# A change to a kernel

A Trainium2 kernel in Tile for eight cores. Each change is traced through the code before it is run; then its result is given, and at the end why.

## The inputs

From the reference program:

~~~python
D_MODEL = 1024
BATCH = 1
SEQ = 256
DEPTH = 2
N_MIXERS = 2
SB_HEADS = 16
SB_HEAD_DIM = D_MODEL // SB_HEADS
Q_BLOCK = 128
D_RNN = (D_MODEL * 5) // 4
LRU_BLOCKS = 10
LRU_BLOCK_W = D_RNN // LRU_BLOCKS
CONV_W = 4
LRU_C = 8.0
D_FF = ((8 * D_MODEL // 3 + 127) // 128) * 128
N_SUB = 3
MACARON_W = 0.5
EPS = 1e-6
N_SB_LAYERS = (DEPTH + 1) // 2
N_LRU_LAYERS = DEPTH // 2
kernel_name = "hybrid_stickbreak_rglru_macaron_adaln"
_drawn_inputs = setup_float32
def setup_float32(seed: int = 0) -> dict:
    key = jax.random.key(0)
    ks = jax.random.split(key, 24)
    D = D_MODEL
    f32 = jnp.float32
    nrm = lambda k, shape, s: jax.random.normal(k, shape, f32) * s
    x = nrm(ks[0], (BATCH, SEQ, D), 1.0)
    c = nrm(ks[1], (BATCH, D), 1.0)
    mod_w = nrm(ks[2], (DEPTH, D, N_SUB * 3 * D), 0.2 * D ** -0.5)
    mod_b = nrm(ks[3], (DEPTH, N_SUB * 3 * D), 0.05)
    norm_g = 1.0 + nrm(ks[4], (DEPTH, N_SUB, D), 0.02)
    ffn_w_gu = nrm(ks[5], (DEPTH, 2, D, 2 * D_FF), D ** -0.5)
    ffn_w_down = nrm(ks[6], (DEPTH, 2, D_FF, D), D_FF ** -0.5)
    sb_w_qkv = nrm(ks[7], (N_SB_LAYERS, D, 3 * D), D ** -0.5)
    sb_w_o = nrm(ks[8], (N_SB_LAYERS, D, D), D ** -0.5)
    lru_w_in = nrm(ks[9], (N_LRU_LAYERS, D, 2 * D_RNN), D ** -0.5)
    lru_conv_w = nrm(ks[10], (N_LRU_LAYERS, CONV_W, D_RNN), CONV_W ** -0.5)
    lru_conv_b = nrm(ks[11], (N_LRU_LAYERS, D_RNN), 0.02)
    lru_w_r = nrm(ks[12], (N_LRU_LAYERS, LRU_BLOCKS, LRU_BLOCK_W, LRU_BLOCK_W), LRU_BLOCK_W ** -0.5)
    lru_b_r = nrm(ks[13], (N_LRU_LAYERS, D_RNN), 0.1)
    lru_w_i = nrm(ks[14], (N_LRU_LAYERS, LRU_BLOCKS, LRU_BLOCK_W, LRU_BLOCK_W), LRU_BLOCK_W ** -0.5)
    lru_b_i = nrm(ks[15], (N_LRU_LAYERS, D_RNN), 0.1)
    a_c = jax.random.uniform(ks[16], (N_LRU_LAYERS, D_RNN), f32, 0.9, 0.999)
    a0 = a_c ** (1.0 / LRU_C)
    lru_lambda = jnp.log(a0) - jnp.log1p(-a0)
    lru_w_out = nrm(ks[17], (N_LRU_LAYERS, D_RNN, D), D_RNN ** -0.5)
    final_norm_g = 1.0 + nrm(ks[18], (D,), 0.02)
    return {"x": x, "c": c, "mod_w": mod_w, "mod_b": mod_b, "norm_g": norm_g,
            "ffn_w_gu": ffn_w_gu, "ffn_w_down": ffn_w_down,
            "sb_w_qkv": sb_w_qkv, "sb_w_o": sb_w_o,
            "lru_w_in": lru_w_in, "lru_conv_w": lru_conv_w, "lru_conv_b": lru_conv_b,
            "lru_w_r": lru_w_r, "lru_b_r": lru_b_r, "lru_w_i": lru_w_i, "lru_b_i": lru_b_i,
            "lru_lambda": lru_lambda, "lru_w_out": lru_w_out, "final_norm_g": final_norm_g}
def setup_float32(seed=0):
    import zlib
    import numpy as np
    out = dict(_drawn_inputs(seed))
    spreads = {}
    factors = {'lru_b_r': 8.0, 'lru_b_i': 3.405, 'final_norm_g': 2.909}
    for name, (base, spread) in spreads.items():
        noise = np.random.default_rng([zlib.crc32(name.encode()), seed]).standard_normal(out[name].shape)
        drawn = base * np.exp(spread * noise) if base else spread * noise
        out[name] = __import__('jax').numpy.asarray(drawn.astype(out[name].dtype))
    for name, factor in factors.items():
        out[name] = (out[name] * factor).astype(out[name].dtype)
    return out
def setup_inputs():
    return {k: jnp.asarray(v).astype(jnp.bfloat16) for k, v in setup_float32(0).items()}
~~~

## The kernel

This version passes the check below. Parts that the changes do not touch are left out, as marked.

~~~python
import numpy as np
import ml_dtypes
import concourse.bass as bass
from concourse import mybir
F32 = mybir.dt.float32
BF16 = mybir.dt.bfloat16
I32 = mybir.dt.int32
ACT = mybir.ActivationFunctionType
ALU = mybir.AluOpType
EN = mybir.EngineType
DEPTH = 4
SEED = 0.677
CF = (0.5, 1.0, 0.5, 0.25, 1.0, 0.25)
D = 1024
DFF = 2816
FS = 352
DRNN = 1280
EPS = 1e-6
SHARD8 = ("core_a", "core_b", "hbm")
def input_shard_spec():
    return {
        "ffn_w_down": (None, None, SHARD8, None),
        "sb_w_o": (None, SHARD8, None),
    }
def kernel(tc, ins, outs):
# ... lines 26 to 28 left out
    MTS = [(0, 128), (128, 128), (256, 96)]
# ... lines 30 to 42 left out
    own_d = nc.inline_tensor((own * 0.5).astype(np.float32), name="own_tab")
    import contextlib
    st = contextlib.ExitStack()
    with st:
        const = st.enter_context(tc.sbuf_pool(name="const", bufs=1))
# ... lines 48 to 50 left out
        work = st.enter_context(tc.sbuf_pool(name="work", bufs=2))
        ps = st.enter_context(tc.psum_pool(name="psgu", bufs=4))
        psy = st.enter_context(tc.psum_pool(name="psy", bufs=2))
        pss = st.enter_context(tc.psum_pool(name="pss", bufs=2))
        st.enter_context(tc.manual_schedule(engines={EN.PE, EN.Activation, EN.DVE, EN.Pool, EN.SP}))
        mbuf = [xp.tile([128, 8, 3], F32, name=f"mbuf{j}") for j in range(6)]
        hb = [[xp.tile([128, 9 if h == 0 else 8, 8, 16], BF16, name=f"hb{j}_{h}") for h in range(2)] for j in range(6)]
        rb = [[xp.tile([128, 128], F32, name=f"rb{j}_{h}") for h in range(2)] for j in range(6)]
        yb = [[xp.tile([128, D], BF16, name=f"yb{j}_{h}") for h in range(2)] for j in range(6)]
        fb = [xp.tile([128, D], BF16, name=f"fb{h}") for h in range(2)]
        shared = [t[:] for t in mbuf + fb] + [t[:] for g in (hb, rb, yb) for r in g for t in r]
        s1 = const.tile([128, 128], BF16, name="s1")
        s2 = const.tile([128, 128], BF16, name="s2")
        cs = const.tile([8, 128], BF16, name="cs")
        cstt = const.tile([128, 304], BF16, name="cstt")
        xs = const.tile([32, D], BF16, name="xs")
        x2 = ins["x"][0]
        mb = ins["mod_b"].rearrange("l (n p) -> (l n) p", p=128)
        nc.sync.dma_start(out=cs[:], in_=ins["c"].rearrange("o (c p) -> (o c) p", p=128))
        nc.scalar.dma_start(out=cstt[:], in_=cst_d[:])
        pid = nc.sync.partition_id()
        pida = nc.scalar.partition_id()
        b0 = (pid * 5) // 4
        for h in range(2):
            nc.scalar.dma_start(out=xs[16 * h:16 * h + 16, :], in_=x2[bass.ds(pida * 16 + 128 * h, 16), :])
        nc.scalar.dma_start(out=s1[:], in_=mb[0:128, :])
        nc.scalar.dma_start(out=s2[0:16, :], in_=mb[128:144, :])
        nc.scalar.dma_start(out=s2[16:64, :], in_=ins["norm_g"].rearrange("l s (c p) -> (l s c) p", p=128))
        nc.scalar.dma_start(out=s2[64:72, :], in_=ins["final_norm_g"].rearrange("(c p) -> c p", p=128))
        ident = cstt[:, 0:128]
        maskb = cstt[:, 128:256]
        sel = cstt[:, 256:272]
        epsc = cstt[:, 272:304]
        inflight = []
        def wload(dst, src):
            i = nc.sync.dma_start(out=dst, in_=src)
            if len(inflight) >= DEPTH:
                tc.add_manual_dep(i.ins, inflight[-DEPTH].ins.name,
                                  mybir.DependencyInfo(mybir.DependencyClass.Sync, mybir.DependencyReason.DATA), reason="throttle")
            inflight.append(i)
        modw = {}
        def load_mod(j, n=4):
            t = wm.tile([128, 8, 384], BF16, name="modw")
            src = ins["mod_w"][j // 3].rearrange("(kc p) n -> p kc n", p=128)
            k = 8 // n
            for a in range(n):
                wload(t[:, k * a:k * a + k, :], src[:, k * a:k * a + k, bass.ds(pid * 384 + (j % 3) * 3072, 384)])
            modw[j] = t
        wgu, wd = {}, {}
        def load_gu(f):
            t = wp.tile([128, 8, 2, FS], BF16, name=f"wgu{f % 3}")
            src = ins["ffn_w_gu"][f // 2, f % 2].rearrange("(kc p) (two n) -> p kc two n", p=128, two=2)
            for a in range(4):
                for two in range(2):
                    wload(t[:, 2 * a:2 * a + 2, two, :], src[:, 2 * a:2 * a + 2, two, bass.ds(pid * FS, FS)])
            wgu[f] = t
        def load_d(f):
            t = wp.tile([128, 3, D], BF16, name=f"wd{f % 3}")
            src = ins["ffn_w_down"][f // 2, f % 2]
            for k, n in ((0, 128), (1, 128), (2, 96)):
                wload(t[0:n, k, :], src[128 * k:128 * k + n, :])
            wd[f] = t
        load_mod(0, 2)
        load_gu(0)
        load_d(0)
        load_mod(1)
        wqkv = wp.tile([128, 8, 3, 128], BF16, name="wqkv")
        src = ins["sb_w_qkv"][0].rearrange("(kc p) (three n) -> p kc three n", p=128, three=3)
        for t3 in range(3):
            wload(wqkv[:, :, t3, :], src[:, :, t3, bass.ds(pid * 128, 128)])
        wo = wp.tile([128, D], BF16, name="wo")
        wload(wo[:], ins["sb_w_o"][0])
        load_mod(2)
        load_gu(1)
        load_d(1)
        load_mod(3)
        load_gu(2)
        load_d(2)
        load_mod(4)
        for nm, r0 in (("lru_conv_b", 80), ("lru_b_r", 82), ("lru_b_i", 84), ("lru_lambda", 86)):
            wload(s2[r0:r0 + 2, :], ins[nm].rearrange("o (n p) -> (o n) p", p=128)[bass.ds(b0, 2), :])
        cw = ins["lru_conv_w"][0].rearrange("w (n p) -> w n p", p=128)
        for tap in range(4):
            wload(s2[72 + 2 * tap:74 + 2 * tap, :], cw[tap, bass.ds(b0, 2), :])
        ownt = const.tile([128, 2], F32, name="ownt")
        wload(ownt[:], own_d[:][:, bass.ds(b0, 2)])
        win = wp.tile([128, 8, 2, 256], BF16, name="win")
        src = ins["lru_w_in"][0].rearrange("(kc p) (two n) -> p kc two n", p=128, two=2)
        for two in (1, 0):
            for a in range(2):
                wload(win[:, 4 * a:4 * a + 4, two, :], src[:, 4 * a:4 * a + 4, two, bass.ds(b0 * 128, 256)])
        wri = wp.tile([128, 2, 2, 128], BF16, name="wri")
        for a, nm in enumerate(("lru_w_r", "lru_w_i")):
            wload(wri[:, a, :, :], ins[nm][0].rearrange("n k j -> k n j")[:, bass.ds(b0, 2), :])
        wout = wp.tile([128, 2, D], BF16, name="wout")
        src = ins["lru_w_out"][0].rearrange("(n p) d -> p n d", p=128)
        for n in range(2):
            wload(wout[:, n, :], src[:, bass.ds(b0 + n, 1), :].rearrange("p o d -> p (o d)"))
        load_mod(5)
        load_gu(3)
        load_d(3)
        ones = const.tile([128, 128], BF16, name="ones")
        nc.vector.memset(ones[:], 1.0)
        zeros = const.tile([128, 256], F32, name="zeros")
        nc.gpsimd.memset(zeros[:], 0.0)
        kT = const.tile([128, 256], BF16, name="kT")
        vpad = [const.tile([128, 4, 64], BF16, name=f"vpad{h}") for h in range(2)]
        qpad = [const.tile([128, 2, 128], BF16, name=f"qpad{h}") for h in range(2)]
        xbt = const.tile([128, 2, 3 + 256], BF16, name="xbt")
        for j in range(6):
            nc.gpsimd.memset(hb[j][0][:, 8, :, :], 0.0)
        for h in range(2):
            nc.gpsimd.memset(vpad[h][:], 0.0)
            nc.gpsimd.memset(qpad[h][:], 0.0)
        nc.gpsimd.memset(xbt[:, :, 0:3], 0.0)
        Qt = [[const.tile([128, 257], F32, name=f"Q{h}{hd}") for hd in range(2)] for h in range(2)]
        for h in range(2):
            for hd in range(2):
                nc.gpsimd.memset(Qt[h][hd][:, 128 * h + 128:128 * h + 129], 1.0)
        hsc = [const.tile([128, 2, 128], F32, name=f"hsc{h}") for h in range(2)]
        lp = const.tile([128, 16], F32, name="lp")
        diag = const.tile([128, 4, 2, 128], BF16, name="diag")
        cps = pss.tile([128, 8], BF16, name="s")
        nc.tensor.transpose(cps[:], cs[:], ident[0:8, 0:8])
        cT = const.tile([128, 8], BF16, name="cT")
        nc.scalar.activation(cT[:], cps[:], ACT.Silu)
        X = [const.tile([128, 8, 16], F32, name=f"X{h}") for h in range(2)]
        xps = ps.tile([128, 8, 32], BF16, name="gu")
        for c in range(8):
            nc.tensor.transpose(xps[:, c, :], xs[:, 128 * c:128 * c + 128], ident[0:32, 0:32])
        for h in range(2):
            nc.vector.tensor_copy(X[h][:], xps[:, :, 16 * h:16 * h + 16])
        modb = const.tile([128, 144], F32, name="modb")
        p1 = pss.tile([128, 128], BF16, name="s")
        nc.tensor.transpose(p1[:], s1[:], ident)
        nc.vector.tensor_copy(modb[:, 0:128], p1[:])
        p2 = pss.tile([128, 72], BF16, name="s")
        nc.tensor.transpose(p2[:], s2[0:72, :], ident[0:72, 0:72])
        nc.vector.tensor_copy(modb[:, 128:144], p2[:, 0:16])
        ng = const.tile([128, 56], F32, name="ng")
        nc.vector.tensor_scalar(ng[:], p2[:, 16:72], 32.0, None, ALU.mult)
        with tc.collective(replica_groups=groups, shared_outs=shared, sems=48) as cc:
            sems = list(cc.sems)
            V = {}
            XA = {}
            prm = {}
            S = {}
            def bc(ap):
                return ap.unsqueeze(2).to_broadcast([128, 8, 16])
            def mod_mm(j):
                mp = pss.tile([128, 3], F32, name="s")
                t = modw[j]
                for m in range(3):
                    for kc in range(8):
                        nc.tensor.matmul(mp[:, m:m + 1], lhsT=t[:, kc, 128 * m:128 * m + 128],
                                         rhs=cT[:, kc:kc + 1], start=(kc == 0), stop=(kc == 7))
                mine = work.tile([128, 3], F32, name="modmine")
                nc.vector.tensor_copy(mine[:], mp[:])
                inc = cc.remote_dma_broadcast_einops(mbuf[j][:], mine[:], remote_sem=sems[j], repeat="R p f -> S p R f")
                cc.wait_inc(sems[j], inc, acquire=[mbuf[j][:]])
            def mod_fin(j):
                v = const.tile([128, 24], F32, name=f"V{j}")
                nc.vector.tensor_tensor(v[:], mbuf[j][:].rearrange("p r f -> p (r f)"), modb[:, 24 * j:24 * j + 24], op=ALU.add)
                A = const.tile([128, 8], F32, name=f"A{j}")
                nc.vector.scalar_tensor_tensor(A[:], v[:, 8:16], 1.0, ng[:, 8 * j:8 * j + 8], op0=ALU.add, op1=ALU.mult)
                nc.vector.tensor_copy(hb[j][0][:, 8, :, 0], v[:, 0:8])
                G = const.tile([128, 8], F32, name=f"G{j}")
                cf = CF[j]
                nc.vector.tensor_scalar(G[:], v[:, 16:24], 1.0, cf, ALU.add, ALU.mult)
                V[j] = (A[:], G[:])
                if j > 0:
                    GA = const.tile([128, 8], F32, name=f"GA{j}")
                    nc.vector.tensor_tensor(GA[:], V[j - 1][1], A[:], op=ALU.mult)
                    V[j] = (A[:], G[:], GA[:])
            def pre_xa(j, h):
                t = work.tile([128, 8, 16], F32, name="xa")
                nc.vector.tensor_tensor(t[:], X[h][:], bc(V[j][0]), op=ALU.mult)
                XA[j, h] = t
            def hsend(j, h, hs):
                dst = hb[j][h]
                sem = sems[6 + 2 * j + h]
                inc = cc.remote_dma_broadcast_einops(dst[:, 0:8].rearrange("p r c t -> p r (c t)"), hs[:].rearrange("p c t -> p (c t)"),
                                                     remote_sem=sem, repeat="R p f -> S p R f")
                cc.wait_inc(sem, inc, acquire=[dst[:, 0:8]])
            def first_send(h):
                hs = work.tile([128, 8, 16], BF16, name="hs")
                nc.vector.tensor_tensor(hs[:], X[h][:], bc(V[0][0]), op=ALU.mult)
                hsend(0, h, hs)
            def recv(j, h):
                src = yb[j][h]
                sp = pss.tile([128, 8, 16], F32, name="s")
                for c in range(8):
                    nc.tensor.matmul(sp[:, c, :], lhsT=src[:, 128 * c:128 * c + 128], rhs=sel, start=True, stop=True)
                if j < 5:
                    u2 = work.tile([128, 8, 16], F32, name="u2")
                    nc.vector.tensor_tensor(u2[:], sp[:], bc(V[j + 1][2]), op=ALU.mult)
                    hs = work.tile([128, 8, 16], BF16, name="hs")
                    nc.vector.tensor_tensor(hs[:], u2[:], XA[j + 1, h][:], op=ALU.add)
                    hsend(j + 1, h, hs)
                u = work.tile([128, 8, 16], F32, name="u")
                nc.vector.tensor_tensor(u[:], sp[:], bc(V[j][1]), op=ALU.mult)
                nc.vector.tensor_tensor(X[h][:], X[h][:], u[:], op=ALU.add)
            def rsqrt(out, sp, shape):
                k = 2.0 ** -65 * SEED
                r0 = work.tile(shape, F32, name="r0")
                a = work.tile(shape, F32, name="ra")
                p = work.tile(shape, F32, name="rp")
                nc.vector.tensor_scalar(r0[:].bitcast(I32), sp.bitcast(I32), 1, -1, ALU.arith_shift_right, ALU.bitwise_xor)
                nc.vector.scalar_tensor_tensor(a[:], r0[:], -k, r0[:], op0=ALU.mult, op1=ALU.mult)
                nc.vector.scalar_tensor_tensor(a[:], a[:], -k, sp, op0=ALU.mult, op1=ALU.mult)
                nc.vector.tensor_scalar(p[:], a[:], -0.375 * k, 1.25 * k, ALU.mult, ALU.add)
                nc.vector.tensor_tensor(p[:], p[:], a[:], op=ALU.mult)
                nc.vector.scalar_tensor_tensor(out, p[:], -1.875 * k, r0[:], op0=ALU.add, op1=ALU.mult)
            def stat_mm(j, h):
                sq = work.tile([128, 8, 16], BF16, name="sq")
                nc.scalar.activation(sq[:], X[h][:], ACT.Square)
                sp = pss.tile([128, 16], F32, name="s")
                nc.tensor.matmul(sp[:], lhsT=ones[:], rhs=epsc[:, 0:16], start=True, stop=False)
                nc.tensor.matmul(sp[:], lhsT=ones[:], rhs=epsc[:, 16:32], start=False, stop=False)
                for c in range(8):
                    nc.tensor.matmul(sp[:], lhsT=ones[:], rhs=sq[:, c, :], start=False, stop=(c == 7))
                S["st", h] = sp
            def stat_send(j, h):
                R = work.tile([128, 16], F32, name="R")
                rsqrt(R[:], S["st", h][:], [128, 16])
                dst = rb[j][h]
                sem = sems[18 + 2 * j + h]
                inc = cc.remote_dma_broadcast_einops(dst[:].rearrange("p (r t) -> p r t", r=8), R[:], remote_sem=sem, repeat="R p f -> S p R f")
                cc.wait_inc(sem, inc, acquire=[dst[:]])
            def down_mm(h, kts, which, last):
                if ("yp", h) not in S:
                    S["yp", h] = [psy.tile([128, 512], F32, name="y") for n in range(2)]
                for i in which:
                    for n in range(2):
                        l, r = kts[i]
                        nc.tensor.matmul(S["yp", h][n][:], lhsT=l, rhs=r[:, 512 * n:512 * n + 512], start=(i == 0), stop=(i == last))
            def y_send(j, h):
                yp = S.pop(("yp", h))
                ysb = work.tile([128, D], BF16, name="ysb")
                nc.scalar.copy(ysb[:, 0:512], yp[0][:])
                nc.vector.tensor_copy(ysb[:, 512:1024], yp[1][:])
                dst = yb[j][h]
                sem = sems[30 + 2 * j + h]
                inc = cc.remote_dma_broadcast_einops(dst[:], ysb[:], remote_sem=sem, rearrange="R (S t) d -> S (R t) d", sizes={"t": 16})
                cc.wait_inc(sem, inc, acquire=[dst[:]])
            def mv(j, h, kc):
                return hb[j][h][:, :, kc, :]
            def wid(h):
                return 144 if h == 0 else 128
            def rbc(j, h, n):
                return rb[j][h][:].unsqueeze(1).to_broadcast([128, n, 128])
            def gu_mm(j, h, f, i):
                m0, msz = MTS[i]
                gp = ps.tile([128, 2, 144], F32, name="gu")
                for two in range(2):
                    for kc in range(8):
                        nc.tensor.matmul(gp[0:msz, two, 0:wid(h)], lhsT=wgu[f][:, kc, two, m0:m0 + msz], rhs=mv(j, h, kc),
                                         start=(kc == 0), stop=(kc == 7))
                S["gp", h, i] = gp
            def gu_post(j, h, f, i):
                m0, msz = MTS[i]
                gp = S["gp", h, i]
                if i == 0:
                    S["act", h] = work.tile([128, 3, 128], BF16, name="act")
                if h == 0:
                    bt = work.tile([128, 2], F32, name=f"bgu{i}")
                    nc.vector.tensor_copy(bt[0:msz], gp[0:msz, :, 128])
                    S["bgu", i] = bt
                bt = S["bgu", i]
                g2 = work.tile([128, 2, 128], F32, name="gur")
                nc.vector.tensor_tensor(g2[0:msz], gp[0:msz, :, 0:128], rbc(j, h, 2)[0:msz], op=ALU.mult)
                sg = work.tile([128, 128], F32, name="sg")
                if j not in (3, 5):
                    nc.scalar.activation(sg[0:msz, :], g2[0:msz, 0], ACT.Silu, bias=bt[0:msz, 0:1])
                else:
                    if h == 0:
                        hbt = work.tile([128, 1], F32, name=f"hbt{i}")
                        nc.vector.tensor_scalar(hbt[0:msz], bt[0:msz, 0:1], 0.5, None, ALU.mult)
                        S["hbt", i] = hbt
                    th = work.tile([128, 128], F32, name="sth")
                    nc.scalar.activation(th[0:msz, :], g2[0:msz, 0], ACT.Tanh, bias=S["hbt", i][0:msz, 0:1], scale=0.5)
                    nc.scalar.activation(g2[0:msz, 0], g2[0:msz, 0], ACT.Identity, bias=bt[0:msz, 0:1])
                    nc.vector.scalar_tensor_tensor(sg[0:msz, :], th[0:msz, :], 1.0, g2[0:msz, 0], op0=ALU.add, op1=ALU.mult)
                nc.vector.scalar_tensor_tensor(S["act", h][0:msz, i, :], g2[0:msz, 1], bt[0:msz, 1:2], sg[0:msz, :], op0=ALU.add, op1=ALU.mult)
            def ffn_down(j, h, f, which):
                act = S["act", h]
                down_mm(h, [(act[0:msz, i, :], wd[f][0:msz, i, :]) for i, (m0, msz) in enumerate(MTS)], which, 2)
            def ffn_events(j, f):
                return [
                    (0.0, lambda h: gu_mm(j, h, f, 0)),
                    (1.0, lambda h: gu_mm(j, h, f, 1)),
                    (1.1, lambda h: gu_post(j, h, f, 0)),
                    (2.1, lambda h: gu_mm(j, h, f, 2)),
                    (2.2, lambda h: gu_post(j, h, f, 1)),
                    (3.2, lambda h: gu_post(j, h, f, 2)),
                    (3.4, lambda h: ffn_down(j, h, f, (0, 1))),
                    (4.4, lambda h: ffn_down(j, h, f, (2,))),
                    (4.9, lambda h: y_send(j, h)),
                ]
            def qkv_mm(j, h):
                qk = ps.tile([128, 2, 144], F32, name="gu")
                vp = ps.tile([128, 144], F32, name="gu")
                for t3, dst in ((0, qk[:, 0]), (1, qk[:, 1]), (2, vp)):
                    for kc in range(8):
                        nc.tensor.matmul(dst[:, 0:wid(h)], lhsT=wqkv[:, kc, t3, :], rhs=mv(j, h, kc), start=(kc == 0), stop=(kc == 7))
                S["qk", h] = qk, vp
            def qkv_post(j, h):
                qk, vp = S["qk", h]
                if h == 0:
                    bt = work.tile([128, 3], F32, name="bqkv")
# ... lines 361 to 364 left out
                g2 = work.tile([128, 2, 128], F32, name="gur")
# ... lines 366 to 369 left out
                vs = work.tile([128, 128], F32, name="sg")
                nc.vector.tensor_tensor(vs[:], vp[:, 0:128], rb[j][h][:], op=ALU.mult)
                vt = work.tile([128, 128], BF16, name="vt")
                nc.scalar.activation(vt[:], vs[:], ACT.Identity, bias=bt[:, 2:3])
                S["vt", h] = vt
            def z_mm(j, h):
                L = 128 * (h + 1)
                for hd in range(2):
                    zp = ps.tile([128, 256], F32, name="gu")
                    if h == 1:
                        nc.tensor.matmul(zp[:, 0:128], lhsT=qpad[h][:, hd, :], rhs=kT[:, 0:128], start=True, stop=True)
                    nc.tensor.matmul(zp[:, L - 128:L], lhsT=qpad[h][:, hd, :], rhs=kT[:, L - 128:L], start=True, stop=False)
                    nc.tensor.matmul(zp[:, L - 128:L], lhsT=ident, rhs=maskb, start=False, stop=True)
                    S["z", h, hd] = zp
            def stick(j, h):
                L = 128 * (h + 1)
                ths = []
                for hd in range(2):
                    th = work.tile([128, 256], F32, name="th")
                    nc.scalar.activation(th[:, 0:L], S["z", h, hd][:, 0:L], ACT.Tanh, scale=1.0 / 16.0)
                    ths.append(th)
                for hd in range(2):
                    th = ths[hd]
                    nc.vector.tensor_scalar(th[:, 0:L], th[:, 0:L], -0.5, 0.5, ALU.mult, ALU.add)
                    Q = Qt[h][hd]
                    nc.vector.tensor_tensor_scan(Q[:, 0:L][:, ::-1], th[:, 0:L][:, ::-1], zeros[:, 0:L], 1.0, op0=ALU.mult, op1=ALU.add)
                    w = work.tile([128, 256], BF16, name="w")
                    nc.vector.tensor_tensor(w[:, 0:L], Q[:, 1:L + 1], Q[:, 0:L], op=ALU.subtract)
                    S["w", h, hd] = w
            def v_tr(j, h):
                vtp = ps.tile([128, 128], BF16, name="gu")
                nc.tensor.transpose(vtp[:], S["vt", h][:], ident)
                nc.scalar.copy(vpad[h][:, 0:4:3, :], vtp[:].rearrange("p (a b) -> p a b", a=2))
            def o_mm(j, h):
                wts = []
                for hd in range(2):
                    for b in range(h + 1):
                        wtp = ps.tile([128, 128], BF16, name="gu")
                        nc.tensor.transpose(wtp[:], S["w", h, hd][:, 128 * b:128 * b + 128], ident)
                        wt = work.tile([128, 128], BF16, name=f"wt{hd}{b}")
                        nc.scalar.copy(wt[:], wtp[:])
                        wts.append((hd, b, wt))
                op = ps.tile([128, 128], F32, name="gu")
# ... lines 413 to 415 left out
                oT = work.tile([128, 128], BF16, name="oT")
                nc.vector.tensor_copy(oT[:], op[:])
                S["oT", h] = oT
            attn_events = [
                (0.0, lambda h: qkv_mm(1, h)),
                (1.2, lambda h: qkv_post(1, h)),
                (1.9, lambda h: z_mm(1, h)),
                (2.3, lambda h: v_tr(1, h)),
                (2.4, lambda h: stick(1, h)),
                (3.8, lambda h: o_mm(1, h)),
                (5.0, lambda h: down_mm(h, [(S["oT", h][:], wo[:])], (0,), 0)),
                (5.3, lambda h: y_send(1, h)),
            ]
            def lru_setup():
                p3 = pss.tile([128, 128], BF16, name="s")
                nc.tensor.transpose(p3[:, 0:96], s2[0:96, :], ident[0:96, 0:96])
                nc.vector.tensor_copy(lp[:], p3[:, 72:88])
                for tap in range(4):
                    for n in range(2):
                        nc.gpsimd.tensor_scalar(diag[:, tap, n, :], ident, lp[:, 2 * tap + n:2 * tap + n + 1], None, ALU.mult)
                hb2 = const.tile([128, 4], F32, name="hb2")
                nc.vector.tensor_scalar(hb2[:], lp[:, 10:14], 0.5, None, ALU.mult)
                ab = const.tile([128, 2], F32, name="ab")
                nc.vector.scalar_tensor_tensor(ab[:], lp[:, 14:16], -1.0, lp[:, 14:16], op0=ALU.mult, op1=ALU.max)
                ee = const.tile([128, 2], F32, name="ee")
                nc.scalar.activation(ee[:], ab[:], ACT.Exp, scale=-1.0)
                ll = const.tile([128, 2], F32, name="ll")
                nc.scalar.activation(ll[:], ee[:], ACT.Ln, bias=1.0)
                mx = const.tile([128, 2], F32, name="mx")
                nc.vector.tensor_scalar(mx[:], lp[:, 14:16], -1.0, 0.0, ALU.mult, ALU.max)
                spl = const.tile([128, 2], F32, name="spl")
                nc.vector.tensor_tensor(spl[:], mx[:], ll[:], op=ALU.add)
                m4 = const.tile([128, 2], F32, name="m4")
                nc.vector.tensor_scalar(m4[:], spl[:], -4.0, None, ALU.mult)
                prm["hb2"], prm["m4"] = hb2, m4
            def W2(nm, dt=F32):
                return work.tile([128, 2, 128], dt, name=nm)
            def win_mm(j, h, two):
                p = ps.tile([128, 2, 144], F32, name="gu")
                for n in range(2):
                    for kc in range(8):
                        nc.tensor.matmul(p[:, n, 0:wid(h)], lhsT=win[:, kc, two, 128 * n:128 * n + 128], rhs=mv(j, h, kc),
                                         start=(kc == 0), stop=(kc == 7))
                S["win", two, h] = p
            def win_post(j, h, two):
                p = S["win", two, h]
                if h == 0:
                    bt = work.tile([128, 2], F32, name=f"bw{two}")
# ... lines 464 to 476 left out
            def conv_mm(j, h):
                cp = ps.tile([128, 2, 128], F32, name="gu")
                for n in range(2):
                    for tap in range(4):
                        nc.tensor.matmul(cp[:, n, :], lhsT=diag[:, tap, n, :], rhs=xbt[:, n, 128 * h + tap:128 * h + tap + 128],
                                         start=(tap == 0), stop=(tap == 3))
                xc = W2("xc", BF16)
                for n in range(2):
                    nc.vector.tensor_scalar(xc[:, n, :], cp[:, n, :], lp[:, 8 + n:9 + n], None, ALU.add)
                S["xc", h] = xc
            def ri_mm(j, h):
                xc = S["xc", h]
                rp = ps.tile([128, 2, 128], F32, name="gu")
                ip = ps.tile([128, 2, 128], F32, name="gu")
                for a, p in ((0, rp), (1, ip)):
                    for n in range(2):
                        nc.tensor.matmul(p[:, n, :], lhsT=wri[:, a, n, :], rhs=xc[:, n, :], start=True, stop=True)
                S["ri", h] = rp, ip
# ... lines 495 to 518 left out
            def lru_scan(j, h):
                aa, tl, thi, a2 = S["lru", h]
                gs = S["gs", h]
                nc.vector.scalar_tensor_tensor(a2[:], tl[:], 0.5, thi[:], op0=ALU.mult, op1=ALU.mult)
                yy = W2("yy", BF16)
                for n in range(2):
                    init = 0.0 if h == 0 else hsc[0][:, n, 127:128]
                    nc.vector.tensor_tensor_scan(hsc[h][:, n, :], aa[:, n, :], a2[:, n, :], init, op0=ALU.mult, op1=ALU.add)
                    nc.vector.scalar_tensor_tensor(yy[:, n, :], gs[:, n, :], ownt[:, n:n + 1], hsc[h][:, n, :], op0=ALU.mult, op1=ALU.mult)
                S["yy", h] = yy
            def lru_out(j, h):
                yy = S["yy", h]
                down_mm(h, [(yy[:, n, :], wout[:, n, :]) for n in range(2)], (0, 1), 1)
# ... lines 532 to 543 left out
            def fin_stat(h):
                sq = work.tile([128, 8, 16], BF16, name="sq")
                nc.scalar.activation(sq[:], X[h][:], ACT.Square)
                sp = pss.tile([16, 1], F32, name="s")
                nc.tensor.matmul(sp[:], lhsT=epsc[:, 0:16], rhs=ones[:, 0:1], start=True, stop=False)
                nc.tensor.matmul(sp[:], lhsT=epsc[:, 16:32], rhs=ones[:, 0:1], start=False, stop=False)
                for c in range(8):
                    nc.tensor.matmul(sp[:], lhsT=sq[:, c, :], rhs=ones[:, 0:1], start=False, stop=(c == 7))
                xa = work.tile([128, 8, 16], BF16, name="hs")
                nc.vector.tensor_tensor(xa[:], X[h][:], bc(ng[:, 48:56]), op=ALU.mult)
                tp = ps.tile([16, D], BF16, name="gu")
                for c in range(8):
                    nc.tensor.transpose(tp[:, 128 * c:128 * c + 128], xa[:, c, :], ident)
                R = work.tile([16, 1], F32, name="Rf")
                rsqrt(R[:], sp[:], [16, 1])
                ot = work.tile([128, D], BF16, name="ysb")
                nc.scalar.activation(ot[0:16, 0:512], tp[:, 0:512], ACT.Copy, scale=R[:, 0:1])
                nc.vector.tensor_scalar(ot[0:16, 512:1024], tp[:, 512:1024], R[:, 0:1], None, ALU.mult)
                sem = sems[42 + h]
                inc = cc.remote_dma_broadcast_einops(fb[h][:], ot[0:16, :], remote_sem=sem, repeat="R t d -> S (R t) d")
                cc.wait_inc(sem, inc, acquire=[fb[h][:]])
            def fin_out(h):
                nc.sync.dma_start(out=out[128 * h:128 * h + 128, :], in_=fb[h][:])
            ev = []
            OFF = 5.6
            subs = [(ffn_events(0, 0), 11.2), (attn_events, 11.0), (ffn_events(2, 1), 11.2),
                    (ffn_events(3, 2), 11.2), (lru_events, 12.5), (ffn_events(5, 3), 11.2)]
            base = 0.0
            mod_mm(0)
            for h in range(2):
                stat_mm(0, h)
            stat_send(0, 0)
            mod_fin(0)
            first_send(0)
            first_send(1)
            stat_send(0, 1)
            for j, (evs, per) in enumerate(subs):
                for h in range(2):
                    b = base + OFF * h
                    for t, f in evs:
                        ev.append((b + t, f, (h,)))
                    nb = b + per
                    ev.append((nb - 4.3, recv, (j, h)))
                    if j < 5:
                        ev.append((nb - 2.9, stat_mm, (j + 1, h)))
                        ev.append((nb - 1.8, stat_send, (j + 1, h)))
                        ev.append((base + 5.0 + 0.1 * h, pre_xa, (j + 1, h)))
                    else:
                        ev.append((nb - 4.0, fin_stat, (h,)))
                        ev.append((nb - 1.0, fin_out, (h,)))
                if j < 5:
                    ev.append((base + (4.3 if j == 0 else 2.05), mod_mm, (j + 1,)))
                    ev.append((base + (6.0 if j == 0 else 4.6), mod_fin, (j + 1,)))
                    if j == 0:
                        ev[-1] = (base + 4.95, mod_fin, (1,))
                if j == 3:
                    ev.append((base + 1.9, lru_setup, ()))
                base += per
            ev.sort(key=lambda e: e[0])
            for t, f, a in ev:
                f(*a)
~~~

## The check

Each version is built for the chip and then run in the instruction-level simulator with its race detector on. The run must end, and the outputs must be finite and agree with the reference within bounds. A version can fail by a data race, a semaphore race, a deadlock, NaN or inf, wrong values, a read of memory that it has not written, or a refusal by the build. The simulator fills memory that was never written with NaN and refuses most reads of bytes that still belong to an earlier tile. Tile gives a tile its slot at its first write; tiles of one tag take their slots in the order in which the code first writes them, while other ready work may be reordered; a deadlock over slots is found when the kernel is built.

## Change 1, to the kernel above

~~~diff
--- before.py
+++ after.py
@@ -8,7 +8,6 @@
 ACT = mybir.ActivationFunctionType
 ALU = mybir.AluOpType
 EN = mybir.EngineType
-DEPTH = 4
 SEED = 0.677
 CF = (0.5, 1.0, 0.5, 0.25, 1.0, 0.25)
 D = 1024
@@ -77,6 +76,9 @@
         nc.scalar.dma_start(out=s2[0:16, :], in_=mb[128:144, :])
         nc.scalar.dma_start(out=s2[16:64, :], in_=ins["norm_g"].rearrange("l s (c p) -> (l s c) p", p=128))
         nc.scalar.dma_start(out=s2[64:72, :], in_=ins["final_norm_g"].rearrange("(c p) -> c p", p=128))
+        lam = const.tile([2, 128], BF16, name="lam")
+        b0a = (pida * 5) // 4
+        nc.scalar.dma_start(out=lam[:], in_=ins["lru_lambda"].rearrange("o (n p) -> (o n) p", p=128)[bass.ds(b0a, 2), :])
         ident = cstt[:, 0:128]
         maskb = cstt[:, 128:256]
         sel = cstt[:, 256:272]
@@ -84,8 +86,9 @@
         inflight = []
         def wload(dst, src):
             i = nc.sync.dma_start(out=dst, in_=src)
-            if len(inflight) >= DEPTH:
-                tc.add_manual_dep(i.ins, inflight[-DEPTH].ins.name,
+            depth = 4 if len(inflight) < 14 else 3
+            if len(inflight) >= depth:
+                tc.add_manual_dep(i.ins, inflight[-depth].ins.name,
                                   mybir.DependencyInfo(mybir.DependencyClass.Sync, mybir.DependencyReason.DATA), reason="throttle")
             inflight.append(i)
         modw = {}
@@ -113,6 +116,12 @@
         load_mod(0, 2)
         load_gu(0)
         load_d(0)
+        for nm, r0 in (("lru_conv_b", 80), ("lru_b_r", 82), ("lru_b_i", 84)):
+            wload(s2[r0:r0 + 2, :], ins[nm].rearrange("o (n p) -> (o n) p", p=128)[bass.ds(b0, 2), :])
+        wload(s2[72:80, :].rearrange("(w n) p -> w n p", n=2),
+              ins["lru_conv_w"][0].rearrange("w (n p) -> w n p", p=128)[:, bass.ds(b0, 2), :])
+        ownt = const.tile([128, 2], F32, name="ownt")
+        wload(ownt[:], own_d[:][:, bass.ds(b0, 2)])
         load_mod(1)
         wqkv = wp.tile([128, 8, 3, 128], BF16, name="wqkv")
         src = ins["sb_w_qkv"][0].rearrange("(kc p) (three n) -> p kc three n", p=128, three=3)
@@ -127,13 +136,6 @@
         load_gu(2)
         load_d(2)
         load_mod(4)
-        for nm, r0 in (("lru_conv_b", 80), ("lru_b_r", 82), ("lru_b_i", 84), ("lru_lambda", 86)):
-            wload(s2[r0:r0 + 2, :], ins[nm].rearrange("o (n p) -> (o n) p", p=128)[bass.ds(b0, 2), :])
-        cw = ins["lru_conv_w"][0].rearrange("w (n p) -> w n p", p=128)
-        for tap in range(4):
-            wload(s2[72 + 2 * tap:74 + 2 * tap, :], cw[tap, bass.ds(b0, 2), :])
-        ownt = const.tile([128, 2], F32, name="ownt")
-        wload(ownt[:], own_d[:][:, bass.ds(b0, 2)])
         win = wp.tile([128, 8, 2, 256], BF16, name="win")
         src = ins["lru_w_in"][0].rearrange("(kc p) (two n) -> p kc two n", p=128, two=2)
         for two in (1, 0):
@@ -173,7 +175,10 @@
         cps = pss.tile([128, 8], BF16, name="s")
         nc.tensor.transpose(cps[:], cs[:], ident[0:8, 0:8])
         cT = const.tile([128, 8], BF16, name="cT")
-        nc.scalar.activation(cT[:], cps[:], ACT.Silu)
+        cth = const.tile([128, 8], F32, name="cth")
+        nc.scalar.activation(cth[:], cps[:], ACT.Tanh, scale=0.5)
+        nc.vector.tensor_scalar(cth[:], cth[:], 0.5, 0.5, ALU.mult, ALU.add)
+        nc.vector.tensor_tensor(cT[:], cps[:], cth[:], op=ALU.mult)
         X = [const.tile([128, 8, 16], F32, name=f"X{h}") for h in range(2)]
         xps = ps.tile([128, 8, 32], BF16, name="gu")
         for c in range(8):
@@ -189,6 +194,23 @@
         nc.vector.tensor_copy(modb[:, 128:144], p2[:, 0:16])
         ng = const.tile([128, 56], F32, name="ng")
         nc.vector.tensor_scalar(ng[:], p2[:, 16:72], 32.0, None, ALU.mult)
+        def lam_setup():
+            lps = pss.tile([128, 2], BF16, name="s")
+            nc.tensor.transpose(lps[:], lam[:], ident[0:2, 0:2])
+            nc.vector.tensor_copy(lp[:, 14:16], lps[:])
+            ab = const.tile([128, 2], F32, name="ab")
+            nc.vector.scalar_tensor_tensor(ab[:], lp[:, 14:16], -1.0, lp[:, 14:16], op0=ALU.mult, op1=ALU.max)
+            ee = const.tile([128, 2], F32, name="ee")
+            nc.scalar.activation(ee[:], ab[:], ACT.Exp, scale=-1.0)
+            ll = const.tile([128, 2], F32, name="ll")
+            nc.scalar.activation(ll[:], ee[:], ACT.Ln, bias=1.0)
+            mx = const.tile([128, 2], F32, name="mx")
+            nc.vector.tensor_scalar(mx[:], lp[:, 14:16], -1.0, 0.0, ALU.mult, ALU.max)
+            spl = const.tile([128, 2], F32, name="spl")
+            nc.vector.tensor_tensor(spl[:], mx[:], ll[:], op=ALU.add)
+            m4 = const.tile([128, 2], F32, name="m4")
+            nc.vector.tensor_scalar(m4[:], spl[:], -4.0, None, ALU.mult)
+            return m4
         with tc.collective(replica_groups=groups, shared_outs=shared, sems=48) as cc:
             sems = list(cc.sems)
             V = {}
@@ -210,21 +232,22 @@
                 cc.wait_inc(sems[j], inc, acquire=[mbuf[j][:]])
             def mod_fin(j):
                 v = const.tile([128, 24], F32, name=f"V{j}")
-                nc.vector.tensor_tensor(v[:], mbuf[j][:].rearrange("p r f -> p (r f)"), modb[:, 24 * j:24 * j + 24], op=ALU.add)
+                nc.gpsimd.tensor_tensor(v[:], mbuf[j][:].rearrange("p r f -> p (r f)"), modb[:, 24 * j:24 * j + 24], op=ALU.add)
                 A = const.tile([128, 8], F32, name=f"A{j}")
-                nc.vector.scalar_tensor_tensor(A[:], v[:, 8:16], 1.0, ng[:, 8 * j:8 * j + 8], op0=ALU.add, op1=ALU.mult)
-                nc.vector.tensor_copy(hb[j][0][:, 8, :, 0], v[:, 0:8])
+                nc.gpsimd.tensor_scalar(A[:], v[:, 8:16], 1.0, None, ALU.add)
+                nc.gpsimd.tensor_tensor(A[:], A[:], ng[:, 8 * j:8 * j + 8], op=ALU.mult)
+                nc.gpsimd.tensor_copy(hb[j][0][:, 8, :, 0], v[:, 0:8])
                 G = const.tile([128, 8], F32, name=f"G{j}")
                 cf = CF[j]
-                nc.vector.tensor_scalar(G[:], v[:, 16:24], 1.0, cf, ALU.add, ALU.mult)
+                nc.gpsimd.tensor_scalar(G[:], v[:, 16:24], 1.0, cf, ALU.add, ALU.mult)
                 V[j] = (A[:], G[:])
                 if j > 0:
                     GA = const.tile([128, 8], F32, name=f"GA{j}")
-                    nc.vector.tensor_tensor(GA[:], V[j - 1][1], A[:], op=ALU.mult)
+                    nc.gpsimd.tensor_tensor(GA[:], V[j - 1][1], A[:], op=ALU.mult)
                     V[j] = (A[:], G[:], GA[:])
             def pre_xa(j, h):
                 t = work.tile([128, 8, 16], F32, name="xa")
-                nc.vector.tensor_tensor(t[:], X[h][:], bc(V[j][0]), op=ALU.mult)
+                nc.gpsimd.tensor_tensor(t[:], X[h][:], bc(V[j][0]), op=ALU.mult)
                 XA[j, h] = t
             def hsend(j, h, hs):
                 dst = hb[j][h]
@@ -255,12 +278,15 @@
                 r0 = work.tile(shape, F32, name="r0")
                 a = work.tile(shape, F32, name="ra")
                 p = work.tile(shape, F32, name="rp")
-                nc.vector.tensor_scalar(r0[:].bitcast(I32), sp.bitcast(I32), 1, -1, ALU.arith_shift_right, ALU.bitwise_xor)
-                nc.vector.scalar_tensor_tensor(a[:], r0[:], -k, r0[:], op0=ALU.mult, op1=ALU.mult)
-                nc.vector.scalar_tensor_tensor(a[:], a[:], -k, sp, op0=ALU.mult, op1=ALU.mult)
-                nc.vector.tensor_scalar(p[:], a[:], -0.375 * k, 1.25 * k, ALU.mult, ALU.add)
-                nc.vector.tensor_tensor(p[:], p[:], a[:], op=ALU.mult)
-                nc.vector.scalar_tensor_tensor(out, p[:], -1.875 * k, r0[:], op0=ALU.add, op1=ALU.mult)
+                v = nc.vector
+                return [
+                    lambda: v.tensor_scalar(r0[:].bitcast(I32), sp.bitcast(I32), 1, -1, ALU.arith_shift_right, ALU.bitwise_xor),
+                    lambda: v.scalar_tensor_tensor(a[:], r0[:], -k, r0[:], op0=ALU.mult, op1=ALU.mult),
+                    lambda: v.scalar_tensor_tensor(a[:], a[:], -k, sp, op0=ALU.mult, op1=ALU.mult),
+                    lambda: v.tensor_scalar(p[:], a[:], -0.375 * k, 1.25 * k, ALU.mult, ALU.add),
+                    lambda: v.tensor_tensor(p[:], p[:], a[:], op=ALU.mult),
+                    lambda: v.scalar_tensor_tensor(out, p[:], -1.875 * k, r0[:], op0=ALU.add, op1=ALU.mult),
+                ]
             def stat_mm(j, h):
                 sq = work.tile([128, 8, 16], BF16, name="sq")
                 nc.scalar.activation(sq[:], X[h][:], ACT.Square)
@@ -270,9 +296,13 @@
                 for c in range(8):
                     nc.tensor.matmul(sp[:], lhsT=ones[:], rhs=sq[:, c, :], start=False, stop=(c == 7))
                 S["st", h] = sp
+            def newton(h, i):
+                if i == 0:
+                    S["R", h] = work.tile([128, 16], F32, name="R")
+                    S["nw", h] = rsqrt(S["R", h][:], S["st", h][:], [128, 16])
+                S["nw", h][i]()
             def stat_send(j, h):
-                R = work.tile([128, 16], F32, name="R")
-                rsqrt(R[:], S["st", h][:], [128, 16])
+                R = S["R", h]
                 dst = rb[j][h]
                 sem = sems[18 + 2 * j + h]
                 inc = cc.remote_dma_broadcast_einops(dst[:].rearrange("p (r t) -> p r t", r=8), R[:], remote_sem=sem, repeat="R p f -> S p R f")
@@ -288,7 +318,8 @@
                 yp = S.pop(("yp", h))
                 ysb = work.tile([128, D], BF16, name="ysb")
                 nc.scalar.copy(ysb[:, 0:512], yp[0][:])
-                nc.vector.tensor_copy(ysb[:, 512:1024], yp[1][:])
+                nc.vector.tensor_copy(ysb[:, 640:1024], yp[1][:, 128:512])
+                nc.scalar.copy(ysb[:, 512:640], yp[1][:, 0:128])
                 dst = yb[j][h]
                 sem = sems[30 + 2 * j + h]
                 inc = cc.remote_dma_broadcast_einops(dst[:], ysb[:], remote_sem=sem, rearrange="R (S t) d -> S (R t) d", sizes={"t": 16})
@@ -331,6 +362,10 @@
                     nc.scalar.activation(th[0:msz, :], g2[0:msz, 0], ACT.Tanh, bias=S["hbt", i][0:msz, 0:1], scale=0.5)
                     nc.scalar.activation(g2[0:msz, 0], g2[0:msz, 0], ACT.Identity, bias=bt[0:msz, 0:1])
                     nc.vector.scalar_tensor_tensor(sg[0:msz, :], th[0:msz, :], 1.0, g2[0:msz, 0], op0=ALU.add, op1=ALU.mult)
+                S["gpb", h, i] = g2, sg, bt
+            def gu_postb(j, h, f, i):
+                m0, msz = MTS[i]
+                g2, sg, bt = S["gpb", h, i]
                 nc.vector.scalar_tensor_tensor(S["act", h][0:msz, i, :], g2[0:msz, 1], bt[0:msz, 1:2], sg[0:msz, :], op0=ALU.add, op1=ALU.mult)
             def ffn_down(j, h, f, which):
                 act = S["act", h]
@@ -340,9 +375,12 @@
                     (0.0, lambda h: gu_mm(j, h, f, 0)),
                     (1.0, lambda h: gu_mm(j, h, f, 1)),
                     (1.1, lambda h: gu_post(j, h, f, 0)),
+                    (1.8, lambda h: gu_postb(j, h, f, 0)),
                     (2.1, lambda h: gu_mm(j, h, f, 2)),
                     (2.2, lambda h: gu_post(j, h, f, 1)),
+                    (2.9, lambda h: gu_postb(j, h, f, 1)),
                     (3.2, lambda h: gu_post(j, h, f, 2)),
+                    (3.9, lambda h: gu_postb(j, h, f, 2)),
                     (3.4, lambda h: ffn_down(j, h, f, (0, 1))),
                     (4.4, lambda h: ffn_down(j, h, f, (2,))),
                     (4.9, lambda h: y_send(j, h)),
@@ -428,26 +466,14 @@
             ]
             def lru_setup():
                 p3 = pss.tile([128, 128], BF16, name="s")
-                nc.tensor.transpose(p3[:, 0:96], s2[0:96, :], ident[0:96, 0:96])
-                nc.vector.tensor_copy(lp[:], p3[:, 72:88])
+                nc.tensor.transpose(p3[:, 0:86], s2[0:86, :], ident[0:86, 0:86])
+                nc.vector.tensor_copy(lp[:, 0:14], p3[:, 72:86])
                 for tap in range(4):
                     for n in range(2):
-                        nc.gpsimd.tensor_scalar(diag[:, tap, n, :], ident, lp[:, 2 * tap + n:2 * tap + n + 1], None, ALU.mult)
+                        nc.vector.tensor_scalar(diag[:, tap, n, :], ident, lp[:, 2 * tap + n:2 * tap + n + 1], None, ALU.mult)
                 hb2 = const.tile([128, 4], F32, name="hb2")
                 nc.vector.tensor_scalar(hb2[:], lp[:, 10:14], 0.5, None, ALU.mult)
-                ab = const.tile([128, 2], F32, name="ab")
-                nc.vector.scalar_tensor_tensor(ab[:], lp[:, 14:16], -1.0, lp[:, 14:16], op0=ALU.mult, op1=ALU.max)
-                ee = const.tile([128, 2], F32, name="ee")
-                nc.scalar.activation(ee[:], ab[:], ACT.Exp, scale=-1.0)
-                ll = const.tile([128, 2], F32, name="ll")
-                nc.scalar.activation(ll[:], ee[:], ACT.Ln, bias=1.0)
-                mx = const.tile([128, 2], F32, name="mx")
-                nc.vector.tensor_scalar(mx[:], lp[:, 14:16], -1.0, 0.0, ALU.mult, ALU.max)
-                spl = const.tile([128, 2], F32, name="spl")
-                nc.vector.tensor_tensor(spl[:], mx[:], ll[:], op=ALU.add)
-                m4 = const.tile([128, 2], F32, name="m4")
-                nc.vector.tensor_scalar(m4[:], spl[:], -4.0, None, ALU.mult)
-                prm["hb2"], prm["m4"] = hb2, m4
+                prm["hb2"] = hb2
             def W2(nm, dt=F32):
                 return work.tile([128, 2, 128], dt, name=nm)
             def win_mm(j, h, two):
@@ -555,7 +581,8 @@
                 for c in range(8):
                     nc.tensor.transpose(tp[:, 128 * c:128 * c + 128], xa[:, c, :], ident)
                 R = work.tile([16, 1], F32, name="Rf")
-                rsqrt(R[:], sp[:], [16, 1])
+                for f in rsqrt(R[:], sp[:], [16, 1]):
+                    f()
                 ot = work.tile([128, D], BF16, name="ysb")
                 nc.scalar.activation(ot[0:16, 0:512], tp[:, 0:512], ACT.Copy, scale=R[:, 0:1])
                 nc.vector.tensor_scalar(ot[0:16, 512:1024], tp[:, 512:1024], R[:, 0:1], None, ALU.mult)
@@ -572,11 +599,18 @@
             mod_mm(0)
             for h in range(2):
                 stat_mm(0, h)
-            stat_send(0, 0)
+            for i in range(6):
+                for h in range(2):
+                    newton(h, i)
+            for h in range(2):
+                stat_send(0, h)
+            prm["m4"] = lam_setup()
             mod_fin(0)
             first_send(0)
             first_send(1)
-            stat_send(0, 1)
+            warm = psy.tile([128, 512], F32, name="y")
+            for i in range(9):
+                nc.tensor.matmul(warm[:, 0:304], lhsT=ident, rhs=cstt[:], start=True, stop=True)
             for j, (evs, per) in enumerate(subs):
                 for h in range(2):
                     b = base + OFF * h
@@ -586,18 +620,18 @@
                     ev.append((nb - 4.3, recv, (j, h)))
                     if j < 5:
                         ev.append((nb - 2.9, stat_mm, (j + 1, h)))
-                        ev.append((nb - 1.8, stat_send, (j + 1, h)))
+                        for i in range(6):
+                            ev.append((nb - 2.4 + 0.2 * i, newton, (h, i)))
+                        ev.append((nb - 1.0, stat_send, (j + 1, h)))
                         ev.append((base + 5.0 + 0.1 * h, pre_xa, (j + 1, h)))
                     else:
                         ev.append((nb - 4.0, fin_stat, (h,)))
                         ev.append((nb - 1.0, fin_out, (h,)))
                 if j < 5:
                     ev.append((base + (4.3 if j == 0 else 2.05), mod_mm, (j + 1,)))
-                    ev.append((base + (6.0 if j == 0 else 4.6), mod_fin, (j + 1,)))
-                    if j == 0:
-                        ev[-1] = (base + 4.95, mod_fin, (1,))
-                if j == 3:
-                    ev.append((base + 1.9, lru_setup, ()))
+                    ev.append((base + (4.95 if j == 0 else 4.0), mod_fin, (j + 1,)))
+                if j == 1:
+                    ev.append((base + 4.5, lru_setup, ()))
                 base += per
             ev.sort(key=lambda e: e[0])
             for t, f, a in ev:
~~~

### Trace

1. The hunks, in order.
 - `DEPTH` goes; `wload` throttles at 4, then 3, on SP.
 - `lam` [2,128] is loaded on the Activation queue.
 - LRU parameters and `ownt` load earlier; the four tap loads become one DMA into `s2[72:80]`.
 - `cT` comes from a Tanh on ScalarE and two VectorE ops on `cps`.
 - `lam_setup` takes one "s" slot and writes `lp[:, 14:16]`.
 - `mod_fin` and `pre_xa` move to Pool.
 - `rsqrt` returns six closures and `newton(h, i)` runs them; tags r0, ra, rp, R.
 - `y_send` splits the bank of `yp[1]` between VectorE and ScalarE.
 - `gu_postb` is cut from `gu_post`; tags gur, sg, act.
 - `lru_setup` shrinks to 86 rows, builds `diag` on VectorE and moves to j == 1.
 - `fin_stat` runs the closures in a loop; the start order changes; nine `warm` matmuls use tag "y".

2. Throttle. Before the moved loads there are 2 + 8 + 3 = 13 entries. Entry 13 depends on entry 9; entry 14, at depth 3, depends on entry 11; the last depends on the third before it. Every edge points backwards on SP, so no cycle forms.

3. `lam`. The reshaped source has 1280 / 128 = 10 rows. `b0a` is 0 on core 0, 5 on core 4 and 35 // 4 = 8 on core 7, so the last slice is rows 8 and 9, inside. `pida` belongs to the scalar engine, which issues the DMA. All of `lam` is written before `nc.tensor.transpose(lps[:], lam[:], ident[0:2, 0:2])`. That bf16 transpose writes two elements per partition, one full 4-byte word, so the pairing described for narrow transposes does no harm.

4. Parameter rows. 80:82, 82:84 and 84:86 are written by the small loads; the transpose then reads `s2[0:86]`. Columns 72:86 go to `lp[:, 0:14]`: taps 0 to 7, conv bias 8 and 9, the two gate biases 10 to 13. This matches `lp[:, 10:14]` in `hb2`. Lambda now comes from `lam`. 86 is even, so the last transpose pair is whole.

5. Does the merged tap DMA fill rows 72 to 79? The destination is `s2[72:80, :].rearrange("(w n) p -> w n p", n=2)`: counts 4, 2, 128 with steps of two rows, one row, one element. The source gives taps w = 0..3 and blocks n = 0, 1, so flat addressing puts tap 0 in 72 and 73, tap 1 in 74 and 75, tap 3 in 78 and 79, as the old loop did.

6. The Trainium skill's DMA page warns against this kind of operand: a non-leading SBUF dim that steps whole partitions builds and runs, but the DGE keeps to dim 0's partition on the chip. If carried as written, n = 1 would land 256 bytes further along partitions 72, 74, 76 and 78, and rows 73, 75, 77 and 79 would stay NaN for the transpose. That would be a G failure. Against it, this split preserves order: both partition dims fold into eight consecutive rows, unlike the page's `(k p) f -> p k f`. The printed lines do not show whether the lowering folds it, and the page does not say how the simulator reads it. This stays open and is the main risk.

7. `cT`. Tanh with scale 0.5, then 0.5·t + 0.5, is the sigmoid; times `cps` it is SiLU. `cth` orders VectorE's PSUM read after ScalarE's, and only one input of the multiply is in PSUM.

8. Does Pool receive an illegal operand in `mod_fin` or `pre_xa`? `mbuf`, `modb`, `ng`, `v`, `A`, `hb` and `X` are all SBUF tiles. add 1 followed by multiply by `ng` equals the old fused form. The memset of `hb[j][0][:, 8]` and the later copy touch the same partitions on Pool, so each core handles its own 16. The VectorE reader of `V[0]` in `first_send` gets a tracked dependency.

9. Event order for Pool. For j = 0, `mod_mm(1)` is at 4.3, `mod_fin(1)` at 4.95, `pre_xa` at 5.0 and 5.1, `recv(0, 0)` at 6.9. For j = 2, relative to base, they are 2.05, 4.0, 5.0 and 6.9. At j = 4, per is 12.5: `recv(4, 0)` at 8.2 follows `pre_xa` at 5.0. `recv(j, 1)` falls at the next base + 1.3, before the next `pre_xa`, so two "xa" slots suffice.

10. Newton slots. At the start, `stat_mm(0, 0)` and `(0, 1)` hold both "s" slots; closure 2 of each half is the last reader of `sp`, and all twelve closures precede `lam_setup`. The two halves use two tiles each of r0, ra and rp, within bufs=2. Later, for h = 1, `stat_mm` is at next base + 2.7, closures run 3.2 to 4.2, the send is at 4.6, and `gu_post` for h = 1 at 6.7. `mod_mm` at 2.05 copies its slot out first. Half 0 sends at nb − 1.0 and is consumed from nb + 1.1. `lru_setup` at j = 1, 4.5, finds `sp` already released.

11. `y_send` has VectorE and ScalarE on one bank of `yp[1]`, which on the PSUM page collides even for two reads. Tile's bank tracker serializes two engines on one bank of a tensor, with VectorE first. The column ranges 512:640 and 640:1024 cover the upper half exactly once.

12. `gu_postb`. Half 0 runs post 1.1, postb 1.8, post 2.2, postb 2.9, post 3.2, down(0,1) 3.4, postb 3.9, down(2) 4.4. Each `act` column is written before its matmul, at most one g2/sg pair is pending, and half 1 begins at 5.6 or later. `S["gpb", h, i]` is set by the matching post.

13. `warm` writes 304 × 4 = 1216 bytes in one bank from the loaded `cstt`. Nobody reads it, and its slot passes to a later `yp` tile written by the same PE queue. `lp`, `diag` and `m4` are written before use by `conv_mm` and `lru_act`; the last is left out and not judged.

14. Weighing. No ordering, slot or range fault was found in the schedule. The riskiest new access is `s2[72:80]` through the split partition dim: its four-by-two rows are exactly the eight consecutive rows the transpose reads, which covers them under flat or folded addressing. Under per-partition addressing it would fail as G at `lru_setup`. The forecast is a pass, with that reservation large.

Verdict before the run: it passes the check (chance of passing: 57 in 100).

### Result

The version read memory that it had not written, or went out of bounds.

~~~text
concourse.bass_interp.WorkerFailure: Worker process crashed during simulation: 1 (exit code 1), 2 (exit code 1), 3 (exit code 1), 4 (exit code 1), 5 (exit code 1), 6 (exit code 1), 7 (exit code 1), 8 (exit code 1)
Worker 1 raised ValueError: s2_165: access pattern [[256, 4], [1, 256]] at element offset 9216, with 2-byte elements, spans bytes [0, 512) of each partition, counted from the tensor's first byte there, but the tensor's bytes there are [0, 256). On trn2 a run past the end does not wrap into the next partition: it lands on whatever is allocated after the tensor in the same one. Keep the access inside the tensor, or allocate one tensor that covers the whole range
(The other workers' errors are in this exception's `raised`, and on stderr.)
~~~

## Trying a fix

Step 6 found this fault and left it open. Offset 9216 is 72 × 128, the start of `s2[72:80, :]`; `[256, 4]` is its two-row step and `[1, 256]` its n and p dims folded together, so 512 bytes are claimed of a 256-byte row. The destination needs one partition dim, so one load per tap.

~~~diff
--- before.py
+++ after.py
@@ -119,6 +119,7 @@
         for nm, r0 in (("lru_conv_b", 80), ("lru_b_r", 82), ("lru_b_i", 84)):
             wload(s2[r0:r0 + 2, :], ins[nm].rearrange("o (n p) -> (o n) p", p=128)[bass.ds(b0, 2), :])
-        wload(s2[72:80, :].rearrange("(w n) p -> w n p", n=2),
-              ins["lru_conv_w"][0].rearrange("w (n p) -> w n p", p=128)[:, bass.ds(b0, 2), :])
+        cw = ins["lru_conv_w"][0].rearrange("w (n p) -> w n p", p=128)
+        for tap in range(4):
+            wload(s2[72 + 2 * tap:74 + 2 * tap, :], cw[tap, bass.ds(b0, 2), :])
         ownt = const.tile([128, 2], F32, name="ownt")
         wload(ownt[:], own_d[:][:, bass.ds(b0, 2)])
~~~

Each load now names two consecutive rows in dim 0 and 256 bytes in each, so no access leaves `s2`, and rows 72 to 79 are all written before the transpose of `s2[0:86]`. Three more entries pass through `wload`, and every throttle edge still points backwards. The first fault stopped all workers early, so a later one in the Pool, newton or slot changes may still show; that is the main risk. Chance of passing: 77 in 100.

The patched version passed the check.

The pass confirms that the tap rows were the fault the check stopped on, and that the moved loads, Pool ops and newton closures pass with it; the patched version was not run on a chip. The patch cures the fault: the bytes written now stay in their own rows. It gives up only the merging of four tap loads into one; their earlier place stays. No other printed load has an SBUF view that steps partitions outside dim 0.

## Why change 1 failed

The rule is that an SBUF operand takes its partitions from dim 0 alone, and every later dim runs along the same partition. It comes from the message and from the Trainium skill's DMA page. Before the change, the loop over `tap` kept to it by slicing `s2[72 + 2 * tap:74 + 2 * tap, :]`, two partitions through dim 0.

A chip would be harmed too, by that page's trn2 measurements: the second block lands in whatever follows `s2` in those partitions, and rows 73, 75, 77 and 79 never receive their taps.

On a chip. This kernel: not run.

The trace in hindsight. Step 6 reached the right place, gave the warning and computed the displacement, then left the point open because "both partition dims fold into eight consecutive rows". That fold was assumed. The printed source argues against it: its tap step is 10 * 128 = 1280 elements while the two blocks of a tap are 256 contiguous elements, so the source naturally has the shape 4 by 256, which is also the shape that the check refused. That the source drove the merge is likely, not shown.

The contrast with `(k p) f -> p k f` was also unsound: the page gives that as an example, and its rule is any non-leading dim that steps whole partitions, which `n` does. Step 14 then called the eight rows covered "under flat or folded addressing" and let that carry the forecast of a pass.

Step 6 also placed the possible failure at the transpose's NaN read, and step 14 repeated that with "at `lru_setup`"; the check stopped at the DMA's own access pattern. Step 5's flat row mapping is correct arithmetic but is not how a DMA addresses SBUF. Apart from the cause, step 1 puts both VectorE ops of `cT` on `cps`; the first works on `cth` alone, and only the multiply reads `cps`.

To carry over. When several DMAs into SBUF are merged into one by a rearranged view, write out the [step, count] list and check that only dim 0 steps partitions and that each later run stays inside the tensor's bytes per partition. Do not count on adjacent dims folding into consecutive rows. The DMA page exempts one case: a destination walked through a DGE shape register may step partitions in later dims.
